# A change to a kernel

A Trainium2 kernel in Tile. Each change is traced through the code before it is run; then its result is given, and at the end why.

## The inputs

From the reference program:

~~~python
D_MODEL = 1024
BATCH = 1
SEQ = 512
DEPTH = 1
DEC_BATCH = 1
DEC_SEQ = 256
PAST_LEN = 128
D_MIX = D_MODEL
D_RG = D_MIX // 2
D_ML = D_MIX - D_RG
RG_BLOCKS = 8
RG_BW = D_RG // RG_BLOCKS
RG_C = 8.0
RG_CONV = 4
ML_HEADS = 4
ML_HD = D_ML // ML_HEADS
ML_CHUNK = 128
D_FF = 3 * D_MODEL
FFN_CONV = 3
N_GATE = 4 * ML_HEADS
N_IN = 2 * D_RG + 4 * D_ML + N_GATE
SPLITS = [D_RG, 2 * D_RG, 2 * D_RG + D_ML, 2 * D_RG + 2 * D_ML, 2 * D_RG + 3 * D_ML, 2 * D_RG + 4 * D_ML]
EPS = 1e-6
kernel_name = "hybrid_rglru_mlstm_bidir_encoder"
_drawn_inputs = setup_inputs
def setup_inputs(seed: int = 0) -> dict:
    key = jax.random.key(seed)
    ks = jax.random.split(key, 24)
    nrm = jax.random.normal
    f_base = jnp.linspace(3.0, 6.0, ML_HEADS)
    u = jax.random.uniform(ks[11], (DEPTH, 2, D_RG), minval=0.9, maxval=0.999)
    pa = u ** (1.0 / RG_C)
    return {
        "x_prompt": nrm(ks[0], (BATCH, SEQ, D_MODEL), jnp.float32),
        "x_sample": nrm(ks[1], (DEC_BATCH, DEC_SEQ, D_MODEL), jnp.float32),
        "norm1_g": 1.0 + 0.02 * nrm(ks[2], (DEPTH, D_MODEL)),
        "w_in": nrm(ks[3], (DEPTH, D_MODEL, N_IN)) * D_MODEL ** -0.5,
        "b_gates": 0.1 * nrm(ks[4], (DEPTH, 4, ML_HEADS)) + jnp.array([0.0, 1.0, 0.0, 1.0])[:, None] * f_base[None, :],
        "rg_conv_w": nrm(ks[5], (DEPTH, RG_CONV, D_RG)) * RG_CONV ** -0.5,
        "rg_conv_b": 0.01 * nrm(ks[6], (DEPTH, D_RG)),
        "rg_wa": nrm(ks[7], (DEPTH, 2, RG_BLOCKS, RG_BW, RG_BW)) * RG_BW ** -0.5,
        "rg_ba": 0.01 * nrm(ks[8], (DEPTH, 2, D_RG)),
        "rg_wx": nrm(ks[9], (DEPTH, 2, RG_BLOCKS, RG_BW, RG_BW)) * RG_BW ** -0.5,
        "rg_bx": 0.01 * nrm(ks[10], (DEPTH, 2, D_RG)),
        "rg_lambda": jnp.log(pa) - jnp.log1p(-pa),
        "ml_norm_g": 1.0 + 0.02 * nrm(ks[12], (DEPTH, D_ML)),
        "w_out": nrm(ks[13], (DEPTH, D_MIX, D_MODEL)) * D_MIX ** -0.5,
        "norm2_g": 1.0 + 0.02 * nrm(ks[14], (DEPTH, D_MODEL)),
        "w_up": nrm(ks[15], (DEPTH, D_MODEL, 2 * D_FF)) * D_MODEL ** -0.5,
        "ffn_conv_w": nrm(ks[16], (DEPTH, FFN_CONV, 2 * D_FF)) * FFN_CONV ** -0.5,
        "ffn_conv_b": 0.01 * nrm(ks[17], (DEPTH, 2 * D_FF)),
        "w_down": nrm(ks[18], (DEPTH, D_FF, D_MODEL)) * D_FF ** -0.5,
        "final_g": 1.0 + 0.02 * nrm(ks[19], (D_MODEL,)),
    }
def setup_inputs(seed=0):
    import zlib
    import numpy as np
    out = dict(_drawn_inputs(seed))
    spreads = {}
    factors = {'rg_ba': 64.0,
     'rg_bx': 64.0,
     'ml_norm_g': 7.636,
     'norm2_g': 4.007,
     'ffn_conv_b': 8.0,
     'final_g': 8.033,
     'rg_conv_b': 3.073}
    for name, (base, spread) in spreads.items():
        noise = np.random.default_rng([zlib.crc32(name.encode()), seed]).standard_normal(out[name].shape)
        drawn = base * np.exp(spread * noise) if base else spread * noise
        out[name] = __import__('jax').numpy.asarray(drawn.astype(out[name].dtype))
    for name, factor in factors.items():
        out[name] = (out[name] * factor).astype(out[name].dtype)
    return out
~~~

## The kernel

This version passes the check below. Parts that the changes do not touch are left out, as marked.

~~~python
from contextlib import ExitStack
import concourse.bass as bass
import concourse.tile as tile
from concourse import mybir
from concourse._compat import with_exitstack
from concourse.masks import make_identity
F32 = mybir.dt.float32
F32R = mybir.dt.float32r
I32 = mybir.dt.int32
AF = mybir.ActivationFunctionType
ALU = mybir.AluOpType
MUL, ADD, SUB, MAX, MIN = ALU.mult, ALU.add, ALU.subtract, ALU.max, ALU.min
P = 128
D = 1024
T1, T2 = 512, 256
NT = (T1 + T2) // P
NP = T1 + T2
HV = ((0, T1), (T1, NP))
EPS = 1e-6
SEQS = ((0, 4), (4, 6))
BIG = 1.0e30
HT = NP // 2
PTOK = (0, 3, 1, 4, 2, 5)
TAIL = 4
RG_W = (7.0, 4.0, 16.0)
ML_W = (2.0, 2.5, 2.0, 2.5)
LOOK = 2
@with_exitstack
def kernel_body(
    ctx: ExitStack,
    tc: tile.TileContext,
    x_tok: bass.AP,
    x_T: bass.AP,
    w_fm: bass.AP,
    w_first: bass.AP,
    w_tm: bass.AP,
    w_o: bass.AP,
    w_rg: bass.AP,
    w_out: bass.AP,
    w_up: bass.AP,
    w_down: bass.AP,
    g1: bass.AP,
    cols: bass.AP,
    b_gates: bass.AP,
    ml_g: bass.AP,
    g2: bass.AP,
    fin_g: bass.AP,
    out: bass.AP,
):
    nc = tc.nc
    V, A, G, PE = nc.vector, nc.scalar, nc.gpsimd, nc.tensor
    cst = ctx.enter_context(tc.tile_pool(name="cst", bufs=1))
    wpool = ctx.enter_context(tc.tile_pool(name="wpool", bufs=14))
    gran = ctx.enter_context(tc.tile_pool(name="gran", bufs=7))
    tiny = ctx.enter_context(tc.tile_pool(name="tiny", bufs=4))
    psb = ctx.enter_context(tc.tile_pool(name="psb", bufs=2, space=bass.MemoryType.PSUM))
    pss = ctx.enter_context(tc.tile_pool(name="pss", bufs=4, space=bass.MemoryType.PSUM))
    dram = ctx.enter_context(tc.tile_pool(name="dram", bufs=1, space=bass.MemoryType.DRAM))
    ctx.enter_context(tc.manual_schedule(engines={mybir.EngineType.PE, mybir.EngineType.SP}))
    def big_ps():
        return psb.tile([P, 1024], F32, tag="big", name="big")
    def sm_ps():
        return pss.tile([P, 512], F32, tag="sm", name="sm")
    def granule(name):
        return gran.tile([P, 4, NP], F32, tag="g", name=name)
    def r32(ap):
        return ap.bitcast(F32R)
    def wtile(name):
        return wpool.tile([P, 1056], F32, tag="u", name=name)
    def rawtile(name):
        return wpool.tile([P, 1056], F32, tag="raw", name=name, bufs=3)
    units = {}
    order = []
    def plan(key, src, n):
        order.append((key, src, n))
    issued = [0]
    def issue_to(i):
        while issued[0] < min(i, len(order)):
            key, src, n = order[issued[0]]
            issued[0] += 1
            if n is None:
                units[key] = src()
                continue
            raw = rawtile("w_raw")
            nc.sync.dma_start(raw[:, 0:n], src)
            if key[0] == "gw":
                t = wtile("w_gw")
                hi, lo = t[:, 0:n], t[:, 528 : 528 + n]
            else:
                hi, lo = wtile("w_hi")[:, 0:n], wtile("w_lo")[:, 0:n]
            A.activation(r32(hi), raw[:, 0:n], AF.Copy)
            G.tensor_tensor(r32(lo), raw[:, 0:n], hi, op=SUB)
            units[key] = (r32(hi), r32(lo))
    def unit(*key, look=LOOK):
        i = [o[0] for o in order].index(key)
        issue_to(i + 1 + look)
        return units.pop(key)
    plan(("v", 0, 0), w_tm[0, 0], 1056)
    plan(("v", 0, 1), w_tm[0, 1], 1056)
    plan(("gw", 0), w_rg[0], 512)
    plan(("gw", 1), w_rg[1], 512)
# ... lines 102 to 112 left out
    def up_set(j):
        g, v = rawtile("w_g"), rawtile("w_v")
        nc.sync.dma_start(g[:, 0:1024], w_up[j])
        nc.sync.dma_start(v[:, 0:1024], w_up[24 + j])
        a11, a12 = g[:, 0:512], g[:, 512:1024]
        a21, a22 = v[:, 0:512], v[:, 512:1024]
        st = wpool.tile([P, 1536], F32, tag="S", name="w_S", bufs=1)
        s2, s4, s3 = (st[:, 512 * i : 512 * i + 512] for i in range(3))
        gh, gl = wtile("w_gh"), wtile("w_gl")
        A.activation(r32(gh[:, 0:1024]), g[:, 0:1024], AF.Copy)
        G.tensor_tensor(r32(gl[:, 0:1024]), g[:, 0:1024], gh[:, 0:1024], op=SUB)
        V.tensor_tensor(s3, a11, a21, op=SUB)
        G.tensor_tensor(a21, a21, a22, op=ADD)
        V.tensor_tensor(s2, a21, a11, op=SUB)
        V.tensor_tensor(s4, a12, s2, op=SUB)
        sh, sl = wtile("w_sh"), wtile("w_sl")
        A.activation(r32(sh[:, 0:1024]), st[:, 0:1024], AF.Copy)
        G.tensor_tensor(r32(sl[:, 0:1024]), st[:, 0:1024], sh[:, 0:1024], op=SUB)
        vh, vl = wtile("w_vh"), wtile("w_vl")
        A.activation(r32(vh[:, 0:1024]), v[:, 0:1024], AF.Copy)
        G.tensor_tensor(r32(vl[:, 0:1024]), v[:, 0:1024], vh[:, 0:1024], op=SUB)
        s3t = wtile("w_s3")
        A.activation(r32(s3t[:, 0:512]), s3, AF.Copy)
        G.tensor_tensor(r32(s3t[:, 528:1040]), s3, s3t[:, 0:512], op=SUB)
        def half(h, l, i):
            return r32(h[:, 512 * i : 512 * i + 512]), r32(l[:, 512 * i : 512 * i + 512])
        return {1: half(gh, gl, 0), 2: half(gh, gl, 1), 6: half(sh, sl, 0), 3: half(sh, sl, 1),
                5: half(vh, vl, 0), 4: half(vh, vl, 1), 7: (r32(s3t[:, 0:512]), r32(s3t[:, 528:1040]))}
    for j in range(24):
        plan(("up", j), (lambda j=j: up_set(j)), None)
    for h in range(2):
        for k in range(24):
            plan(("down", h, k), w_down[k], 1024)
    def fm_mms(ps, wh, wl, xh, xl, first, last, halves=(0, 1)):
        seq = [(wh, xh), (wh, xl), (wl, xh)]
        for i, (w, x) in enumerate(seq):
            for hf in halves:
                lo, hi = HV[hf]
                dst = ps[hf][:, 0 : hi - lo] if isinstance(ps, tuple) else ps[:, lo:hi]
                PE.matmul(
                    dst,
                    lhsT=w,
                    rhs=x[:, lo:hi],
                    start=first and i == 0,
                    stop=last and i == 2,
                )
    g1c = cst.tile([P, 8], F32, name="g1c")
    nc.scalar.dma_start(g1c[:], g1)
    ones = cst.tile([P, P], F32, name="ones")
    V.memset(ones[:], 1.0)
    warm = sm_ps()
    for _ in range(8):
        PE.matmul(warm[:, 0:P], lhsT=ones[:], rhs=ones[:], start=True, stop=True)
    pre = cst.tile([P, 1], F32, name="pre")
    A.activation(pre[:], ones[:, 0:1], AF.Copy)
    x0, w0 = wtile("xraw"), rawtile("wraw")
    nc.sync.dma_start(x0[:, 0:T1], x_T[0, :, 0:T1])
    nc.sync.dma_start(w0[:, 0:P], w_first[0, :, 0:P])
    nc.sync.dma_start(x0[:, T1:NP], x_T[0, :, T1:NP])
    nc.sync.dma_start(w0[:, P:384], w_first[0, :, P:384])
    col = cst.tile([P, cols.shape[1]], F32, name="col")
    names = [("cw", 16), ("cb", 4), ("ba", 8), ("bx", 8), ("lam", 8), ("fw", 144), ("fb", 48)]
    off, cs = 0, {}
    for nm, n in names:
        cs[nm] = col[:, off : off + n]
        off += n
    bg = cst.tile([P, 16], F32, name="bg")
    ident = cst.tile([P, P], F32, name="ident")
    make_identity(nc, ident[:])
    tri, msk = [], []
    for d in range(2):
        sgn = 1 if d == 0 else -1
        t = cst.tile([P, P], F32, name=f"tri{d}")
        G.memset(t[:], 1.0)
        G.affine_select(t[:], t[:], pattern=[[sgn, P]], compare_op=ALU.is_ge, fill=0.0,
                        base=0, channel_multiplier=-sgn)
        tri.append(t)
        m = cst.tile([P, P], F32, name=f"msk{d}")
        G.memset(m[:], 0.0)
        G.affine_select(m[:], m[:], pattern=[[sgn, P]], compare_op=ALU.is_ge, fill=BIG,
                        base=0, channel_multiplier=-sgn)
        msk.append(m)
    def rsqrt(ss, n, inv, out_tile):
        x = tiny.tile([P, n], F32, tag="nx", name="nx")
        V.tensor_scalar(x[:], ss, inv, EPS, op0=MUL, op1=ADD)
        y = out_tile
        V.tensor_scalar(y.bitcast(I32), x[:].bitcast(I32), -0.5, float(0x5F3759DF), op0=MUL, op1=ADD)
        for _ in range(3):
            t = tiny.tile([P, n], F32, tag="nt", name="nt")
            V.tensor_tensor(t[:], y, y, op=MUL)
            V.scalar_tensor_tensor(t[:], t[:], -0.5, x[:], op0=MUL, op1=MUL)
            V.scalar_tensor_tensor(y, t[:], 1.5, y, op0=ADD, op1=MUL)
    def log1pexp_nabs(f, n):
        na = tiny.tile([P, n], F32, tag=f"l0{n}", name="na", bufs=1)
        V.tensor_scalar(na[:], f, -1.0, None, op0=MUL)
        V.tensor_tensor(na[:], na[:], f, op=MIN)
        y = tiny.tile([P, n], F32, tag=f"l1{n}", name="ly", bufs=1)
        A.activation(y[:], na[:], AF.Exp)
        w = tiny.tile([P, n], F32, tag=f"l2{n}", name="lw", bufs=1)
# ... lines 212 to 214 left out
        s = tiny.tile([P, n], F32, tag=f"l3{n}", name="ls", bufs=1)
# ... lines 216 to 225 left out
    def XH(k):
        return r32(xgh[k // 4][:, k % 4, :])
    def XL(k):
        return r32(xgl[k // 4][:, k % 4, :])
    ps3 = [big_ps(), big_ps(), (sm_ps(), sm_ps())]
    for k in range(8):
        if k:
            raww, raw = rawtile("wraw"), wtile("xraw")
            nc.sync.dma_start(raww[:, 0:384], w_first[k])
            nc.sync.dma_start(raw[:, 0:NP], x_T[k])
            if k == 2:
                nc.sync.dma_start(col[:], cols)
                nc.sync.dma_start(bg[:], b_gates.to_broadcast([P, 16]))
        else:
            raww, raw = w0, x0
        gk = g1c[:, k : k + 1]
        whl = wtile("whl")
        whi, wlo = whl[:, 0:384], whl[:, 512:896]
        xcuts, wcuts = (HV, ((0, P), (P, 384))) if k == 0 else (((0, NP),), ((0, 384),))
        for (a, b), (c, d) in zip(xcuts, wcuts):
            A.activation(XH(k)[:, a:b], raw[:, a:b], AF.Copy, scale=gk)
            if k:
                A.activation(r32(whi[:, c:d]), raww[:, c:d], AF.Copy)
            else:
                V.tensor_copy(r32(whi[:, c:d]), raww[:, c:d])
            V.scalar_tensor_tensor(XL(k)[:, a:b], raw[:, a:b], gk, xgh[k // 4][:, k % 4, a:b], op0=MUL, op1=SUB)
            G.tensor_tensor(r32(wlo[:, c:d]), raww[:, c:d], whi[:, c:d], op=SUB)
        A.activation(raw[:, 0:NP], raw[:, 0:NP], AF.Square)
        if k:
            V.tensor_tensor(x0[:, 0:NP], x0[:, 0:NP], raw[:, 0:NP], op=ADD)
        for m in range(3):
            if k == 7 and m == 1:
                sps = sm_ps()
                for t in range(NT):
                    PE.matmul(sps[:, t : t + 1], lhsT=x0[:, t * P : (t + 1) * P], rhs=ones[:, 0:1],
                              start=True, stop=True)
            w_ = [r32(t[:, m * P : (m + 1) * P]) for t in (whi, wlo)]
            fm_mms(ps3[m], *w_, XH(k), XL(k), k == 0, k == 7)
    issue_to(2)
    c4 = cst.tile([P, 8], F32, name="c4")
    c4m2 = cst.tile([P, 8], F32, name="c4m2")
    hba = cst.tile([P, 16], F32, name="hba")
    def rg_consts():
        L = log1pexp_nabs(cs["lam"], 8)
        V.tensor_scalar(c4[:], cs["lam"], -1.0, 0.0, op0=MUL, op1=MAX)
        V.tensor_tensor(c4[:], c4[:], L[:], op=ADD)
        V.tensor_scalar(c4m2[:], c4[:], -4.0, None, op0=MUL)
        V.tensor_scalar(c4[:], c4[:], 2.0, None, op0=MUL)
        V.tensor_scalar(hba[:, 0:8], cs["ba"], 0.5, None, op0=MUL)
        V.tensor_scalar(hba[:, 8:16], cs["bx"], 0.5, None, op0=MUL)
    rstd = cst.tile([P, NT], F32, name="rstd")
    rsqrt(sps[:, 0:NT], NT, 1.0 / D, rstd[:])
    rg_consts()
    rstdh = cst.tile([P, NT], F32, name="rstdh")
    V.tensor_scalar(rstdh[:], rstd[:], 0.5, None, op0=MUL)
    R = cst.tile([P, NP], F32, name="R")
# ... lines 282 to 285 left out
        live = True
# ... lines 287 to 302 left out
        for _ in f_stream:
            pass
    def fm_tile(m):
        hi, lo = unit("fm", m)
        ps = big_ps()
        for k in range(8):
            fm_mms(ps, hi[:, k * P : (k + 1) * P], lo[:, k * P : (k + 1) * P], XH(k), XL(k), k == 0, k == 7)
            if k < 7:
                yield 0.98
        return ps
    hs = granule("hs")
    rgstack = ExitStack()
    rgp = rgstack.enter_context(tc.tile_pool(name="rgp", bufs=11))
    def rtile(name):
        return rgp.tile([P, NP], F32, tag="rt", name=name)
    def parts(ps):
        if isinstance(ps, tuple):
            return tuple((lo, hi, p[:, 0 : hi - lo]) for (lo, hi), p in zip(HV, ps))
        return ((0, NP, ps[:, 0:NP]),)
    def rg_evac(i, ps):
        for lo, hi, p in parts(ps):
            V.tensor_tensor(hs[:, i, lo:hi], p, R[:, lo:hi], op=MUL)
    def rg_front(i):
        xs = hs[:, i, :]
# ... lines 327 to 340 left out
        hi, lo = gw
# ... lines 342 to 379 left out
    def rg_stream():
# ... lines 381 to 395 left out
        for i in range(4):
            xc, xh, xl = nxt
            gw = unit("gw", i)
            t2 = rgp.tile([P, 2, NP], F32, tag="t2", name="t2", bufs=2)
# ... lines 400 to 417 left out
    gt = cst.tile([P, NT, 16], F32, name="gt")
# ... lines 419 to 437 left out
    def dch(t, d):
        return t[:, 32 * d : 32 * d + 24].rearrange("p (c h) -> p c h", h=4)
    LF = cst.tile([P, 64], F32, name="LF")
    LI = cst.tile([P, 64], F32, name="LI")
    Bc = cst.tile([P, 64], F32, name="Bc")
    Ac = cst.tile([P, 64], F32, name="Ac")
    row = cst.tile([1, 64 * 4], F32, name="row")
    ML, DR, MP, BL = (row[:, 64 * i : 64 * i + 64] for i in range(4))
    AT = cst.tile([64, P], F32, name="AT")
    am = cst.tile([64, 1], F32, name="am")
    DEC = cst.tile([P, 64], F32, name="DEC")
    WG = cst.tile([P, 64], F32, name="WG")
    mcol = cst.tile([64, 1], F32, name="mcol")
    CM = cst.tile([64, P], F32, name="CM")
    WI = cst.tile([64, P], F32, name="WI")
    EM = cst.tile([P, 64], F32, name="EM")
    md = dram.tile([64, P], F32, name="md")
    wd = dram.tile([64, P], F32, name="wd")
    def rv(t, d, cl):
        t = dch(t, d)
        if len(cl) == 1:
            return t[:, cl[0], :]
        return t[:, cl[0] : cl[1] + 1 : cl[1] - cl[0], :]
    def gate_stream():
# ... lines 462 to 467 left out
        L = log1pexp_nabs(LF[:], 64)
# ... lines 469 to 499 left out
        V.tensor_tensor(DR, MP, ML, op=SUB)
# ... lines 501 to 521 left out
    mlp = {}
    mlstack = ExitStack()
    def stile(name):
        return mlp["p"].tile([P, 516], F32, tag="s", name=name)
    def hv(t):
        return t[:, 0:512].rearrange("p (h e) -> p h e", h=4)
    def ktok(c):
        if c in kts:
            return kts.pop(c)
        ps = sm_ps()
        for h in range(4):
            PE.transpose(ps[:, h * P : (h + 1) * P], kT[:, h, c * P : c * P + P], ident[:])
        kt = stile("ktok")
        A.activation(kt[:, 0:512], ps[:], AF.Copy)
        return kt
    def pair_ps(c, d):
        if d == 0 and c < 3:
            return sm_ps(), sm_ps(), None
        t = big_ps()
        return t[:, 0:512], t[:, 512:1024], t[:]
    def vweight(c, d):
        q0 = 32 * d + 4 * c
        vw = stile("vw")
        vwv = vw[:, 0:516].rearrange("p (h e) -> p h e", h=4)
        wg = WG[:, q0 : q0 + 4].rearrange("p (h o) -> p h o", o=1)
        G.tensor_tensor(vwv, v[c], wg.to_broadcast([P, 4, P + 1]), op=MUL)
        return vwv
# ... lines 549 to 574 left out
        G.tensor_tensor(hv(m), hv(m), mk.to_broadcast([P, 4, P]), op=ADD)
# ... lines 576 to 583 left out
    def scores(c, ms):
        sp = sm_ps()
        p0 = c * P
        for h in range(4):
            PE.matmul(sp[:, h * P : (h + 1) * P], lhsT=kT[:, h, p0 : p0 + P], rhs=qT[:, h, p0 : p0 + P],
                      start=True, stop=True)
        for m in ms:
            V.tensor_tensor(m[:, 0:512], m[:, 0:512], sp[:], op=MUL)
    def head_out(c, d, m, wq, C, hc):
        q0 = 32 * d + 4 * c
        nps = pair_ps(c, 0)
        for h in range(4):
            o = (h % 2) * (P + 1)
            PE.matmul(nps[h // 2][:, o : o + P + 1], lhsT=m[:, h * P : (h + 1) * P], rhs=v[c][:, h, :],
                      start=True, stop=C is None)
            if C is not None:
                PE.matmul(nps[h // 2][:, o : o + P + 1], lhsT=wq[:, h * P : (h + 1) * P],
                          rhs=C[:, h * 129 : h * 129 + 129], start=False, stop=True)
        rd = tiny.tile([P, 4], F32, tag="rd", name="rd")
        if nps[2] is None:
            nv = [nps[b][:, 0:258].rearrange("p (j e) -> p j e", j=2) for b in range(2)]
            for b in range(2):
                den = nv[b][:, :, P]
                V.tensor_tensor(rd[:, 2 * b : 2 * b + 2], den, EM[:, q0 + 2 * b : q0 + 2 * b + 2], op=MAX)
                V.scalar_tensor_tensor(rd[:, 2 * b : 2 * b + 2], den, -1.0, rd[:, 2 * b : 2 * b + 2], op0=MUL, op1=MAX)
        else:
            nv4 = nps[2].rearrange("p (b e) -> p b e", b=2)[:, :, 0:258].rearrange("p b (j e) -> p b j e", j=2)
            nv = [nv4[:, b] for b in range(2)]
# ... lines 612 to 617 left out
        for h in range(4):
            b, j = divmod(h, 2)
            dst = hc[:, h * P : (h + 1) * P]
            if d == 0:
                V.tensor_scalar(dst, nv[b][:, j, 0:P], rd[:, h : h + 1], None, op0=MUL)
            else:
                V.scalar_tensor_tensor(dst, nv[b][:, j, 0:P], rd[:, h : h + 1], dst, op0=MUL, op1=ADD)
    def head_norm(hc):
        mlg = mlp["g"]
        ssh = tiny.tile([P, 4], F32, tag="ssh", name="ssh")
        for h in range(4):
            j_ = tiny.tile([P, P], F32, tag="junk", name="junk", bufs=1)
            A.activation(j_[:], hc[:, h * P : (h + 1) * P], AF.Square, accum_out=ssh[:, h : h + 1])
        rs = tiny.tile([P, 4], F32, tag="rs", name="rs")
        rsqrt(ssh[:], 4, 1.0 / P, rs[:])
        for h in range(4):
            V.scalar_tensor_tensor(hc[:, h * P : (h + 1) * P], hc[:, h * P : (h + 1) * P], rs[:, h : h + 1],
                                   mlg[:, h * P : (h + 1) * P], op0=MUL, op1=MUL)
    def ml_stream():
        yield "rg"
        mlp["p"] = mlstack.enter_context(tc.tile_pool(name="ml", bufs=22))
        mlg = stile("mlg")
        mlp["g"] = mlg
        nc.scalar.dma_start(mlg[:, 0:512], ml_g.to_broadcast([P, 512]))
        V.tensor_scalar(mlg[:, 0:512], mlg[:, 0:512], 0.5, None, op0=MUL)
        yield "k"
        for s0, s1 in SEQS:
            C = None
            for c in range(s1 - 1, s0, -1):
# ... lines 647 to 651 left out
                C = state_step(c, 1, kt, vwv, C)
# ... lines 653 to 655 left out
        def prepare(c):
            upd = c not in (3, 5)
            return [weights_of(c, 0), weights_of(c, 1)], (vweight(c, 0) if upd else None)
        nxt = prepare(0)
        yield 1.0
# ... lines 661 to 664 left out
        for c in range(NT):
            if c in (0, 4):
                Cf = None
            cur, vwv = nxt
            hc = stile("h")
            if c + 1 < NT:
                nxt = prepare(c + 1)
            yield ML_W[2]
            head_out(c, 0, *cur[0], Cf, hc)
            yield ML_W[0]
            if vwv is not None:
                Cf = state_step(c, 0, kt, vwv, Cf)
            yield ML_W[1]
            head_out(c, 1, *cur[1], Cb.get(c), hc)
            if c + 1 < NT:
                if nxt[1] is not None:
                    kt = ktok(c + 1)
                scores(c + 1, [nxt[0][0][0], nxt[0][1][0]])
            head_norm(hc)
            hml.append(hc)
            done.add(f"h{c}")
            yield ML_W[3]
    def o_tile(c, j, us, tail):
        p0 = c * P
        ps = sm_ps()
        terms = [(k, i) for k in range(8) for i in range(3)]
        if tail:
            terms = [(k, 1) for k in range(8)] + [(k, i) for k in range(8) for i in (0, 2)]
        for n, (k, i) in enumerate(terms):
            hi, lo = us[k // 4]
            w = lo if i == 2 else hi
            x = XL(k) if i == 1 else XH(k)
            o = (k % 4) * 256
            PE.matmul(ps[:, 0:256], lhsT=x[:, p0 : p0 + P], rhs=w[:, o : o + 256], start=n == 0, stop=n == 23)
            if n == 11:
                yield 1.32
        ot = stile("ot")
        A.activation(ot[:, 0:256], ps[:, 0:256], AF.Tanh, scale=rstdh[:, c : c + 1])
        opend.append((c, j, ot))
        yield 1.32
    opend = []
    def fill_stream():
        yield from v_group(0)
        ps = yield from fm_tile(3)
# ... lines 709 to 725 left out
        for i in range(0, 4, 2):
            gg = []
            for j in range(2):
                ps = yield from fm_tile(12 + i + j)
                t = wtile("gg")
                V.tensor_tensor(t[:, 0:NP], ps[:, 0:NP], R[:], op=MUL)
                gg.append(t)
                yield 0.98
            for j in range(2):
                A.activation(gg[j][:, 0:NP], gg[j][:, 0:NP], AF.Gelu_apprx_tanh)
                V.tensor_tensor(hs[:, i + j, :], hs[:, i + j, :], gg[j][:, 0:NP], op=MUL)
        for j in range(2):
            us = [unit("o", 2 * j + i) for i in range(2)]
            for c in range(NT):
                while len(opend) >= 4:
                    yield None
                yield from o_tile(c, j, us, j == 1 and c == NT - 1)
    def main_stream():
        yield from rg_stream()
        yield from gate_stream()
        yield from ml_stream()
    def apply_ready():
        for e in list(opend):
            c, j, ot = e
            if f"h{c}" in done:
                dst = hml[c][:, 256 * j : 256 * j + 256]
                V.scalar_tensor_tensor(dst, ot[:, 0:256], 1.0, dst, op0=ADD, op1=MUL)
                opend.remove(e)
    def fill_with_apply():
        for cost in fill_stream():
            apply_ready()
            yield cost
# ... lines 758 to 760 left out
    for i in range(4):
        A.activation(r32(mh0[:, i, :]), hs[:, i, :], AF.Copy)
        V.tensor_tensor(r32(ml0[:, i, :]), hs[:, i, :], mh0[:, i, :], op=SUB)
    x2 = [[None, None] for _ in range(NT)]
    def evac(c, hf, ps):
        if x2[c][hf] is None:
            x2[c][hf] = stile("x2")
            nc.sync.dma_start(x2[c][hf][:, 0:512], x_tok[c, :, hf * 512 : hf * 512 + 512])
        xx = x2[c][hf][:, 0:512]
        V.tensor_tensor(xx, ps[:, 0:512], xx, op=ADD)
        return xx
    def tm_mms(ps, acts, units, hf, first=True, last=True):
        n = len(units)
        for k in range(n):
            (ah, al), (wh, wl) = acts[k], units[k]
            for i, (a, w) in enumerate(((ah, wh), (al, wh), (ah, wl))):
                PE.matmul(ps[:, 0:512], lhsT=a, rhs=w[:, hf * 512 : hf * 512 + 512],
                          start=first and k == 0 and i == 0, stop=last and k == n - 1 and i == 2)
    def square(c, i, xx, n):
        if i == 0:
            sums[c] = tiny.tile([P, 4], F32, tag="s2", name="s2")
        j_ = stile("sq")
        A.activation(j_[:, 0:n], xx, AF.Square, accum_out=sums[c][:, i : i + 1])
    sums = {}
    def tok_rstd(c):
        s2 = sums.pop(c)
        pre = tiny.tile([P, 3], F32, tag="pre", name="pre")
        V.tensor_scalar(pre[:, 0:1], s2[:, 0:1], 1.0 / D, EPS, op0=MUL, op1=ADD)
        last = s2[:, 1:2]
        rt = tiny.tile([P, 3], F32, tag="rt", name="rt")
        A.activation(rt[:, 0:1], last, AF.Sqrt, bias=pre[:, 0:1], scale=1.0 / D)
        V.tensor_scalar(pre[:, 2:3], last, 1.0 / D, pre[:, 0:1], op0=MUL, op1=ADD)
        V.tensor_scalar(pre[:, 2:3], pre[:, 2:3], -0.5, None, op0=MUL)
        V.reciprocal(rt[:, 1:2], rt[:, 0:1])
        V.scalar_tensor_tensor(rt[:, 2:3], rt[:, 1:2], rt[:, 1:2], pre[:, 2:3], op0=MUL, op1=MUL)
        V.scalar_tensor_tensor(rt[:, 0:1], rt[:, 2:3], 1.5, rt[:, 1:2], op0=ADD, op1=MUL)
        return rt[:, 0:1]
    for n in range(2):
        us = [unit("out", 2 * n + i) for i in range(2)]
        for c in range(NT):
            p0 = c * P
            acts = [(r32(mh0[:, 2 * n + i, p0 : p0 + P]), r32(ml0[:, 2 * n + i, p0 : p0 + P])) for i in range(2)]
            for hf in range(2):
                ps = sm_ps()
                tm_mms(ps, acts, us, hf)
                evac(c, hf, ps)
    x2d = dram.tile([NT, P, D], F32, name="x2d")
    HQ = {i: granule(f"hq{i}") for i in (1, 5, 3, 2, 7, 6, 4)}
    def quad(x):
        return x[:, 0:512].rearrange("p (k t) -> p k t", k=4)
    def put(i, o, x, eng):
        hi, lo = HQ[i][:, :, o : o + P], HQ[i][:, :, HT + o : HT + o + P]
        A.activation(r32(hi), quad(x), AF.Copy)
        eng.tensor_tensor(r32(lo), quad(x), hi, op=SUB)
    def mix_T(c):
        ps = sm_ps()
        for h in range(4):
            PE.transpose(ps[:, h * P : (h + 1) * P], hml[c][:, h * P : (h + 1) * P], ident[:])
        th, tl = stile("mth"), stile("mtl")
        A.activation(r32(th[:, 0:512]), ps[:], AF.Copy)
        V.tensor_tensor(r32(tl[:, 0:512]), ps[:], th[:, 0:512], op=SUB)
        return th, tl
    gb = rawtile("g2b")
    nc.sync.dma_start(gb[:, 0:D], g2.to_broadcast([P, D]))
    def norm2_front(c):
        rr = tok_rstd(c)
        xs = []
        for hf in range(2):
            xn = stile("xn")
            V.scalar_tensor_tensor(xn[:, 0:512], x2[c][hf][:, 0:512], rr, gb[:, hf * 512 : hf * 512 + 512],
                                   op0=MUL, op1=MUL)
            nc.sync.dma_start(x2d[c, :, hf * 512 : hf * 512 + 512], x2[c][hf][:, 0:512])
            xs.append(xn)
        return xs
    xq = {}
    def norm2_back(c, xs):
        got = []
        for hf in range(2):
            ps = sm_ps()
            for h in range(4):
                PE.transpose(ps[:, h * P : (h + 1) * P], xs[hf][:, h * P : (h + 1) * P], ident[:])
            x = stile("xq")
            if hf:
                V.tensor_copy(x[:, 0:512], ps[:])
            else:
                A.activation(x[:, 0:512], ps[:], AF.Copy)
            got.append(x)
        if c < 3:
            xq[c] = got
            put(1, c * P, got[0], G)
            put(2, c * P, got[1], G)
            return
        o = (c - 3) * P
        x11, x21 = xq.pop(c - 3)
        x12, x22 = got
        t = [stile("tq") for _ in range(4)]
        t1, t2, t3, t4 = (x[:, 0:512] for x in t)
        V.tensor_tensor(t1, x12[:, 0:512], x11[:, 0:512], op=SUB)
        put(5, o, t[0], V)
        V.tensor_tensor(t2, x22[:, 0:512], t1, op=SUB)
        put(6, o, t[1], V)
        G.tensor_tensor(t3, x22[:, 0:512], x12[:, 0:512], op=SUB)
        put(7, o, t[2], G)
        V.tensor_tensor(t4, x21[:, 0:512], t2, op=SUB)
        put(3, o, x22, G)
        put(4, o, t[3], V)
    us = [unit("out", 4 + i, look=1) for i in range(4)]
    mt = {PTOK[0]: mix_T(PTOK[0])}
    fr = {}
    for n, c in enumerate(PTOK):
        if n + 1 < NT:
            mt[PTOK[n + 1]] = mix_T(PTOK[n + 1])
        th, tl = mt.pop(c)
        acts = [(r32(th[:, i * P : i * P + P]), r32(tl[:, i * P : i * P + P])) for i in range(4)]
        for hf in range(2):
            ps = sm_ps()
            tm_mms(ps, acts, us, hf)
            square(c, hf, evac(c, hf, ps), 512)
        fr[c] = norm2_front(c)
        if n:
            norm2_back(PTOK[n - 1], fr.pop(PTOK[n - 1]))
    def prod(bank, w, i, first, a=0, b=HT):
        hq = HQ[i]
        seq = [(k, j) for k in range(4) for j in range(3)]
        for n, (k, j) in enumerate(seq):
            wt = w[i][1 if j == 2 else 0][:, k * P : k * P + P]
            off = HT if j == 1 else 0
            PE.matmul(bank[:, a:b], lhsT=wt, rhs=r32(hq[:, k, off + a : off + b]),
                      start=first and n == 0, stop=n == len(seq) - 1, skip_group_check=True)
    actd = dram.tile([24, P, NP], F32, name="actd")
    ffs = ExitStack()
    ffp = None
    def etile(name):
        return ffp.tile([P, HT], F32, tag="e", name=name)
    def vtile(name):
        return ffp.tile([P, NP], F32, tag="v", name=name, bufs=7)
    def banks(j):
        if j % 2 == 0:
            t = [big_ps(), big_ps()]
            return [t[i // 2][:, 512 * (i % 2) : 512 * (i % 2) + HT] for i in range(4)]
        return [sm_ps()[:, 0:HT] for _ in range(4)]
    def conv(x, m):
        fw, fb = cs["fw"], cs["fb"]
        t = vtile("cv")
        A.activation(t[:], x[:], AF.Identity, bias=fb[:, m : m + 1], scale=fw[:, 48 + m : 49 + m])
        for lo, hi in HV:
            V.scalar_tensor_tensor(t[:, lo + 1 : hi], x[:, lo : hi - 1], fw[:, m : m + 1], t[:, lo + 1 : hi],
                                   op0=MUL, op1=ADD)
            V.scalar_tensor_tensor(t[:, lo : hi - 1], x[:, lo + 1 : hi], fw[:, 96 + m : 97 + m], t[:, lo : hi - 1],
                                   op0=MUL, op1=ADD)
        return t
    spill = []
    def up_block(j, w, bk, begun=()):
        ba, bb, bc, bd = bk
        p1, q, wv = etile("p1"), etile("q"), etile("wv")
        gt_, vl_ = vtile("gt"), vtile("vl")
        def run(bank, i, first):
            if i not in begun:
                prod(bank, w, i, first)
        run(ba, 1, True)
        A.activation(p1[:], ba, AF.Copy)
        run(bd, 7, True)
        run(bb, 6, True)
        V.tensor_tensor(q[:], bb, p1[:], op=ADD)
        V.tensor_tensor(wv[:], bd, q[:], op=ADD)
        run(bc, 5, True)
        V.tensor_tensor(vl_[:, HT:NP], bc, wv[:], op=ADD)
        prod(ba, w, 2, False)
        A.activation(gt_[:, 0:HT], ba, AF.Copy)
        prod(bd, w, 4, False)
        V.tensor_tensor(vl_[:, 0:HT], bd, q[:], op=ADD)
        prod(bc, w, 3, False)
        V.tensor_tensor(gt_[:, HT:NP], bc, q[:], op=ADD)
        cv = conv(vl_, 24 + j)
        cg = conv(gt_, j)
        A.activation(cg[:], cg[:], AF.Gelu_apprx_tanh)
        V.tensor_tensor(cg[:], cg[:], cv[:], op=MUL)
        if spill:
            spill.pop()()
        spill.append(lambda: nc.sync.dma_start(actd[j], cg[:]))
    w0 = unit("up", 0, look=0)
    bk0 = banks(0)
    early = list(zip((0, 1, 2, 3), (1, 6, 5, 7)))
    for b, i in early:
        prod(bk0[b], w0, i, True, 0, 2 * P)
    norm2_back(PTOK[-1], fr.pop(PTOK[-1]))
    for b, i in early:
        prod(bk0[b], w0, i, False, 2 * P, HT)
    mlstack.close()
    ffp = ffs.enter_context(tc.tile_pool(name="ffp", bufs=7, reuse_waits="tile"))
    for j in range(24):
        w = unit("up", j, look=1) if j else w0
        if j == 0:
            issue_to([o[0] for o in order].index(("up", 1)) + 1)
        up_block(j, w, banks(j) if j else bk0, (1, 5, 6, 7) if j == 0 else ())
    spill.pop()()
    ffs.close()
    dp = ctx.enter_context(tc.tile_pool(name="dp", bufs=6, reuse_waits="tile"))
    mlp["p"] = dp
    fgb = rawtile("fgb")
    nc.sync.dma_start(fgb[:, 0:D], fin_g.to_broadcast([P, D]))
    def final(c, ps):
        z = None
        for hf in range(2):
            xx = x2[c][hf][:, 0:512]
            V.tensor_tensor(xx, ps[hf], xx, op=ADD)
            square(c, hf, xx, 512)
            if hf == 0:
                z = stile("z")[:, 0:512]
                G.tensor_tensor(z, xx, fgb[:, 0:512], op=MUL)
        rr = tok_rstd(c)
        V.scalar_tensor_tensor(xx, xx, rr, fgb[:, 512:1024], op0=MUL, op1=MUL)
        A.activation(z, z, AF.Copy, scale=rr)
        nc.scalar.dma_start(out[c, :, 0:512], z)
        nc.sync.dma_start(out[c, :, 512:1024], xx)
    def load_act(h, k):
        t = dp.tile([P, HT], F32, tag="ar", name="a_raw", bufs=5)
        nc.sync.dma_start(t[:], actd[k, :, h * HT : h * HT + HT])
        ah = dp.tile([P, HT], F32, tag="ah", name="a_hi", bufs=6)
        al = dp.tile([P, HT], F32, tag="al", name="a_lo", bufs=6)
        A.activation(r32(ah[:]), t[:], AF.Copy)
        V.tensor_tensor(r32(al[:]), t[:], ah[:], op=SUB)
        return ah, al
    acts = {}
    aorder = [(h, k) for h in range(2) for k in range(24)]
    def act(h, k):
        i = aorder.index((h, k))
        for key in aorder[i : i + 4]:
            if key not in acts and key[0] * 24 + key[1] > act.top:
                acts[key] = load_act(*key)
                act.top = key[0] * 24 + key[1]
        return acts.pop((h, k))
    act.top = -1
    for h in range(2):
        xr = granule("xr")[:].rearrange("p a b -> p (a b)")
        for c in range(3):
            for hf in range(2):
                x2[3 * h + c][hf] = xr[:, 1024 * c + 512 * hf : 1024 * c + 512 * hf + 512]
        bk = []
        for c in range(3):
            if c == (2 if h == 0 else 0):
                bk.append((sm_ps()[:, 0:512], sm_ps()[:, 0:512]))
            else:
                t = big_ps()
                bk.append((t[:, 0:512], t[:, 512:1024]))
        def mms(a, u, c, hf, k):
            (ah, al), (wh, wl) = a, u
            for i, (x, w) in enumerate(((ah, wh), (al, wh), (ah, wl))):
                PE.matmul(bk[c][hf], lhsT=r32(x[:, c * P : c * P + P]), rhs=w[:, hf * 512 : hf * 512 + 512],
                          start=k == 0 and i == 0, stop=k == 23 and i == 2)
        for k in range(24 - TAIL):
            a = act(h, k)
            u = unit("down", h, k)
            for c in range(3):
                for hf in range(2):
                    mms(a, u, c, hf, k)
            if k == 12:
                for c in range(3):
                    for hf in range(2):
                        nc.sync.dma_start(x2[3 * h + c][hf][:, 0:512], x2d[3 * h + c, :, hf * 512 : hf * 512 + 512])
        rest = [(act(h, k), unit("down", h, k), k) for k in range(24 - TAIL, 24)]
        for c in range(3):
            for hf in range(2):
                for a, u, k in rest:
                    mms(a, u, c, hf, k)
            final(3 * h + c, bk[c])
def _pack(inputs):
    import numpy as np
    g = {k: np.asarray(v) for k, v in inputs.items()}
    x = np.concatenate([g["x_prompt"].reshape(T1, D), g["x_sample"].reshape(T2, D)], 0)
    def fm(w):
        n = w.shape[1] // P
        return w.reshape(8, P, n, P).transpose(2, 1, 0, 3).reshape(n, P, 8 * P)
    w_in = g["w_in"][0]
    rg, gate, q, k, v, o, gt = np.split(w_in, [512, 1024, 1536, 2048, 2560, 3072], axis=1)
    w_fm = fm(np.concatenate([rg, q, k, gate], 1))
    w_tm = np.zeros((2, 2, P, 4 * 264), w_in.dtype)
    for j in range(2):
        a = np.concatenate([v[:, 256 * j : 256 * j + 256], gt[:, 8 * j : 8 * j + 8]], 1)
        w_tm[j] = a.reshape(2, 4, P, 264).transpose(0, 2, 1, 3).reshape(2, P, 4 * 264)
    w_o = o.reshape(2, 4, P, 2, 256).transpose(3, 0, 2, 1, 4).reshape(4, P, 1024)
    wr = np.zeros((4, P, 2, 2, P), w_in.dtype)
    for j, nm in enumerate(("rg_wa", "rg_wx")):
        w = g[nm][0]
        for d in range(2):
            for b in range(8):
                i, s = divmod(b, 2)
                wr[i, 64 * s : 64 * s + 64, d, j, 64 * s : 64 * s + 64] = w[d, b]
    w_rg = wr.reshape(4, P, 512)
    def ch(a):
        return np.asarray(a).reshape(-1, P).T
    cols = np.concatenate(
        [ch(g["rg_conv_w"][0]), ch(g["rg_conv_b"][0]), ch(g["rg_ba"][0]), ch(g["rg_bx"][0]),
         ch(g["rg_lambda"][0]), ch(g["ffn_conv_w"][0]), ch(g["ffn_conv_b"][0])], 1)
    return {
        "x_tok": x.reshape(NT, P, D),
        "x_T": x.T.reshape(8, P, NP),
        "w_fm": w_fm,
        "w_first": np.ascontiguousarray(rg[:, 0:384]).reshape(8, P, 384),
        "w_tm": w_tm,
        "w_o": w_o,
        "w_rg": w_rg,
        "w_out": g["w_out"][0].reshape(8, P, D),
        "w_up": fm(g["w_up"][0]),
        "w_down": g["w_down"][0].reshape(24, P, D),
        "g1": ch(g["norm1_g"][0]),
        "cols": cols,
        "b_gates": g["b_gates"].reshape(1, 16),
        "ml_g": g["ml_norm_g"].reshape(1, 512),
        "g2": g["norm2_g"].reshape(1, D),
        "fin_g": g["final_g"].reshape(1, D),
    }
def kernel(**inputs):
# ... lines 1074 to 1077 left out
    from concourse.bass_utils import run_bass_kernel_spmd as _run
    nc = _bacc.Bacc("TRN2", target_bir_lowering=False, num_devices=1,
                     dynamic_dma_scratch_size=1024)
    arrays, args = {}, []
    for name, a in _pack(inputs).items():
        a = _np.ascontiguousarray(a)
        arrays[f"in_{name}_dram"] = a
        args.append(nc.dram_tensor(f"in_{name}_dram", a.shape, _mybir.dt.from_np(a.dtype), kind="ExternalInput").ap())
    args.append(nc.dram_tensor("out_0_dram", (NT, P, D), F32, kind="ExternalOutput").ap())
# ... lines 1087 to 1092 left out
~~~

## The check

Each version is built for the chip and then run in the instruction-level simulator with its race detector on. The run must end, and the outputs must be finite and agree with the reference within bounds. A version can fail by a data race, a semaphore race, a deadlock, NaN or inf, wrong values, a read of memory that it has not written, or a refusal by the build. The simulator fills memory that was never written with NaN and refuses most reads of bytes that still belong to an earlier tile. Tile gives a tile its slot at its first write; tiles of one tag take their slots in the order in which the code first writes them, while other ready work may be reordered; a deadlock over slots is found when the kernel is built. The race detector takes semaphore waits and drains, with what follows from them, as order. Queue order serves between TensorE's matmuls and transposes, except in the row-tile case below; on another engine it does not order a compute instruction's write after an earlier compute instruction's read, whatever the distance. It also counts as data races, when nothing orders them, two engines on one PSUM bank and 32-partition quadrant, reads included; two matmuls from different row tiles of one tiling mode into one bank and quadrant; and two Pool instructions in which different Q7 cores both read or both write the same 16 partitions, the cores being counted from each operand's start partition. A wait on an engine's compute instruction covers its earlier compute instructions. Most reads of SBUF or PSUM bytes last written under another tensor's name are refused, padding included.

## Change 1, to the kernel above

~~~diff
--- before.py
+++ after.py
@@ -53,8 +53,9 @@
     wpool = ctx.enter_context(tc.tile_pool(name="wpool", bufs=14))
     gran = ctx.enter_context(tc.tile_pool(name="gran", bufs=7))
     tiny = ctx.enter_context(tc.tile_pool(name="tiny", bufs=4))
-    psb = ctx.enter_context(tc.tile_pool(name="psb", bufs=2, space=bass.MemoryType.PSUM))
-    pss = ctx.enter_context(tc.tile_pool(name="pss", bufs=4, space=bass.MemoryType.PSUM))
+    pstack = ExitStack()
+    psb = pstack.enter_context(tc.tile_pool(name="psb", bufs=2, space=bass.MemoryType.PSUM))
+    pss = pstack.enter_context(tc.tile_pool(name="pss", bufs=4, space=bass.MemoryType.PSUM))
     dram = ctx.enter_context(tc.tile_pool(name="dram", bufs=1, space=bass.MemoryType.DRAM))
     ctx.enter_context(tc.manual_schedule(engines={mybir.EngineType.PE, mybir.EngineType.SP}))
     def big_ps():
@@ -89,7 +90,7 @@
             else:
                 hi, lo = wtile("w_hi")[:, 0:n], wtile("w_lo")[:, 0:n]
             A.activation(r32(hi), raw[:, 0:n], AF.Copy)
-            G.tensor_tensor(r32(lo), raw[:, 0:n], hi, op=SUB)
+            (V if key[0] == "down" else G).tensor_tensor(r32(lo), raw[:, 0:n], hi, op=SUB)
             units[key] = (r32(hi), r32(lo))
     def unit(*key, look=LOOK):
         i = [o[0] for o in order].index(key)
@@ -776,10 +777,9 @@
             for i, (a, w) in enumerate(((ah, wh), (al, wh), (ah, wl))):
                 PE.matmul(ps[:, 0:512], lhsT=a, rhs=w[:, hf * 512 : hf * 512 + 512],
                           start=first and k == 0 and i == 0, stop=last and k == n - 1 and i == 2)
-    def square(c, i, xx, n):
+    def square(c, i, xx, n, j_):
         if i == 0:
             sums[c] = tiny.tile([P, 4], F32, tag="s2", name="s2")
-        j_ = stile("sq")
         A.activation(j_[:, 0:n], xx, AF.Square, accum_out=sums[c][:, i : i + 1])
     sums = {}
     def tok_rstd(c):
@@ -833,10 +833,10 @@
             xs.append(xn)
         return xs
     xq = {}
-    def norm2_back(c, xs):
+    def norm2_back(c, xs, new_ps=sm_ps):
         got = []
         for hf in range(2):
-            ps = sm_ps()
+            ps = new_ps()
             for h in range(4):
                 PE.transpose(ps[:, h * P : (h + 1) * P], xs[hf][:, h * P : (h + 1) * P], ident[:])
             x = stile("xq")
@@ -875,7 +875,7 @@
         for hf in range(2):
             ps = sm_ps()
             tm_mms(ps, acts, us, hf)
-            square(c, hf, evac(c, hf, ps), 512)
+            square(c, hf, evac(c, hf, ps), 512, stile("sq"))
         fr[c] = norm2_front(c)
         if n:
             norm2_back(PTOK[n - 1], fr.pop(PTOK[n - 1]))
@@ -892,38 +892,38 @@
     ffp = None
     def etile(name):
         return ffp.tile([P, HT], F32, tag="e", name=name)
-    def vtile(name):
-        return ffp.tile([P, NP], F32, tag="v", name=name, bufs=7)
-    def banks(j):
-        if j % 2 == 0:
-            t = [big_ps(), big_ps()]
-            return [t[i // 2][:, 512 * (i % 2) : 512 * (i % 2) + HT] for i in range(4)]
-        return [sm_ps()[:, 0:HT] for _ in range(4)]
-    def conv(x, m):
+    def vtile(name, bufs=5):
+        return ffp.tile([P, NP], F32, tag="v", name=name, bufs=bufs)
+    pstack.close()
+    ps8 = ctx.enter_context(tc.tile_pool(name="ps8", bufs=5, space=bass.MemoryType.PSUM, reuse_waits="tile"))
+    def bank():
+        return ps8.tile([P, 512], F32, tag="b", name="b")
+    def conv(x, m, lo, hi):
         fw, fb = cs["fw"], cs["fb"]
-        t = vtile("cv")
-        A.activation(t[:], x[:], AF.Identity, bias=fb[:, m : m + 1], scale=fw[:, 48 + m : 49 + m])
-        for lo, hi in HV:
-            V.scalar_tensor_tensor(t[:, lo + 1 : hi], x[:, lo : hi - 1], fw[:, m : m + 1], t[:, lo + 1 : hi],
-                                   op0=MUL, op1=ADD)
-            V.scalar_tensor_tensor(t[:, lo : hi - 1], x[:, lo + 1 : hi], fw[:, 96 + m : 97 + m], t[:, lo : hi - 1],
-                                   op0=MUL, op1=ADD)
-        return t
+        t, n = ps8.tile([P, 512], F32, tag="c", name="cv", bufs=3), hi - lo
+        A.activation(t[:, 0:n], x[:, lo:hi], AF.Identity, bias=fb[:, m : m + 1], scale=fw[:, 48 + m : 49 + m])
+        V.scalar_tensor_tensor(t[:, 1:n], x[:, lo : hi - 1], fw[:, m : m + 1], t[:, 1:n], op0=MUL, op1=ADD)
+        V.scalar_tensor_tensor(t[:, 0 : n - 1], x[:, lo + 1 : hi], fw[:, 96 + m : 97 + m], t[:, 0 : n - 1],
+                               op0=MUL, op1=ADD)
+        return t[:, 0:n]
     spill = []
-    def up_block(j, w, bk, begun=()):
-        ba, bb, bc, bd = bk
+    def up_block(j, w, begun=None):
+        begun = begun or {}
         p1, q, wv = etile("p1"), etile("q"), etile("wv")
         gt_, vl_ = vtile("gt"), vtile("vl")
-        def run(bank, i, first):
-            if i not in begun:
-                prod(bank, w, i, first)
-        run(ba, 1, True)
+        def run(i):
+            if i in begun:
+                return begun[i][:, 0:HT]
+            t = bank()[:, 0:HT]
+            prod(t, w, i, True)
+            return t
+        ba = run(1)
         A.activation(p1[:], ba, AF.Copy)
-        run(bd, 7, True)
-        run(bb, 6, True)
+        bd = run(7)
+        bb = run(6)
         V.tensor_tensor(q[:], bb, p1[:], op=ADD)
         V.tensor_tensor(wv[:], bd, q[:], op=ADD)
-        run(bc, 5, True)
+        bc = run(5)
         V.tensor_tensor(vl_[:, HT:NP], bc, wv[:], op=ADD)
         prod(ba, w, 2, False)
         A.activation(gt_[:, 0:HT], ba, AF.Copy)
@@ -931,32 +931,50 @@
         V.tensor_tensor(vl_[:, 0:HT], bd, q[:], op=ADD)
         prod(bc, w, 3, False)
         V.tensor_tensor(gt_[:, HT:NP], bc, q[:], op=ADD)
-        cv = conv(vl_, 24 + j)
-        cg = conv(gt_, j)
-        A.activation(cg[:], cg[:], AF.Gelu_apprx_tanh)
-        V.tensor_tensor(cg[:], cg[:], cv[:], op=MUL)
+        cg, a_ = vtile("cg"), vtile("a")
+        for lo, hi in HV:
+            tg = conv(gt_, j, lo, hi)
+            A.activation(cg[:, lo:hi], tg, AF.Gelu_apprx_tanh)
+            tv = conv(vl_, 24 + j, lo, hi)
+            V.tensor_tensor(a_[:, lo:hi], tv, cg[:, lo:hi], op=MUL)
         if spill:
-            spill.pop()()
-        spill.append(lambda: nc.sync.dma_start(actd[j], cg[:]))
+            spill.pop()(nc.sync)
+        spill.append(lambda eng: eng.dma_start(actd[j], a_[:]))
     w0 = unit("up", 0, look=0)
-    bk0 = banks(0)
-    early = list(zip((0, 1, 2, 3), (1, 6, 5, 7)))
-    for b, i in early:
-        prod(bk0[b], w0, i, True, 0, 2 * P)
-    norm2_back(PTOK[-1], fr.pop(PTOK[-1]))
-    for b, i in early:
-        prod(bk0[b], w0, i, False, 2 * P, HT)
+    bk0 = {i: bank() for i in (1, 6, 5, 7)}
+    for i in (1, 6, 5, 7):
+        prod(bk0[i], w0, i, True, 0, 2 * P)
+    norm2_back(PTOK[-1], fr.pop(PTOK[-1]), lambda: ps8.tile([P, 512], F32, tag="c", name="tr", bufs=3))
+    for i in (1, 6, 5, 7):
+        prod(bk0[i], w0, i, False, 2 * P, HT)
     mlstack.close()
-    ffp = ffs.enter_context(tc.tile_pool(name="ffp", bufs=7, reuse_waits="tile"))
+    ffp = ffs.enter_context(tc.tile_pool(name="ffp", bufs=6, reuse_waits="tile"))
+    def load_act(h, k):
+        t = ffp.tile([P, HT], F32, tag="ar", name="a_raw", bufs=5)
+        nc.sync.dma_start(t[:], actd[k, :, h * HT : h * HT + HT])
+        ah = ffp.tile([P, HT], F32, tag="ah", name="a_hi", bufs=3)
+        al = ffp.tile([P, HT], F32, tag="al", name="a_lo", bufs=3)
+        A.activation(r32(ah[:]), t[:], AF.Copy)
+        V.tensor_tensor(r32(al[:]), t[:], ah[:], op=SUB)
+        return ah, al
+    acts = {}
+    aorder = [(h, k) for h in range(2) for k in range(24)]
+    atop = [0]
+    def act_to(i):
+        while atop[0] < min(i, 48):
+            acts[aorder[atop[0]]] = load_act(*aorder[atop[0]])
+            atop[0] += 1
+    def act(h, k):
+        act_to(aorder.index((h, k)) + 3)
+        return acts.pop((h, k))
     for j in range(24):
-        w = unit("up", j, look=1) if j else w0
+        w = unit("up", j, look=1 if j < 23 else 0) if j else w0
         if j == 0:
             issue_to([o[0] for o in order].index(("up", 1)) + 1)
-        up_block(j, w, banks(j) if j else bk0, (1, 5, 6, 7) if j == 0 else ())
-    spill.pop()()
-    ffs.close()
-    dp = ctx.enter_context(tc.tile_pool(name="dp", bufs=6, reuse_waits="tile"))
-    mlp["p"] = dp
+        up_block(j, w, bk0 if j == 0 else None)
+    act_to(3)
+    issue_to([o[0] for o in order].index(("down", 0, 2)))
+    spill.pop()(nc.scalar)
     fgb = rawtile("fgb")
     nc.sync.dma_start(fgb[:, 0:D], fin_g.to_broadcast([P, D]))
     def final(c, ps):
@@ -964,45 +982,25 @@
         for hf in range(2):
             xx = x2[c][hf][:, 0:512]
             V.tensor_tensor(xx, ps[hf], xx, op=ADD)
-            square(c, hf, xx, 512)
+            square(c, hf, xx, 512, vtile("sq"))
             if hf == 0:
-                z = stile("z")[:, 0:512]
+                z = vtile("z")[:, 0:512]
                 G.tensor_tensor(z, xx, fgb[:, 0:512], op=MUL)
         rr = tok_rstd(c)
         V.scalar_tensor_tensor(xx, xx, rr, fgb[:, 512:1024], op0=MUL, op1=MUL)
         A.activation(z, z, AF.Copy, scale=rr)
         nc.scalar.dma_start(out[c, :, 0:512], z)
         nc.sync.dma_start(out[c, :, 512:1024], xx)
-    def load_act(h, k):
-        t = dp.tile([P, HT], F32, tag="ar", name="a_raw", bufs=5)
-        nc.sync.dma_start(t[:], actd[k, :, h * HT : h * HT + HT])
-        ah = dp.tile([P, HT], F32, tag="ah", name="a_hi", bufs=6)
-        al = dp.tile([P, HT], F32, tag="al", name="a_lo", bufs=6)
-        A.activation(r32(ah[:]), t[:], AF.Copy)
-        V.tensor_tensor(r32(al[:]), t[:], ah[:], op=SUB)
-        return ah, al
-    acts = {}
-    aorder = [(h, k) for h in range(2) for k in range(24)]
-    def act(h, k):
-        i = aorder.index((h, k))
-        for key in aorder[i : i + 4]:
-            if key not in acts and key[0] * 24 + key[1] > act.top:
-                acts[key] = load_act(*key)
-                act.top = key[0] * 24 + key[1]
-        return acts.pop((h, k))
-    act.top = -1
+    nb = [0]
+    def down_bank():
+        nb[0] += 1
+        return ps8.tile([P, 512], F32, tag="b" if nb[0] % 8 < 5 else "c", name="d", bufs=5 if nb[0] % 8 < 5 else 3)
     for h in range(2):
         xr = granule("xr")[:].rearrange("p a b -> p (a b)")
         for c in range(3):
             for hf in range(2):
                 x2[3 * h + c][hf] = xr[:, 1024 * c + 512 * hf : 1024 * c + 512 * hf + 512]
-        bk = []
-        for c in range(3):
-            if c == (2 if h == 0 else 0):
-                bk.append((sm_ps()[:, 0:512], sm_ps()[:, 0:512]))
-            else:
-                t = big_ps()
-                bk.append((t[:, 0:512], t[:, 512:1024]))
+        bk = [[down_bank(), down_bank()] for _ in range(3)]
         def mms(a, u, c, hf, k):
             (ah, al), (wh, wl) = a, u
             for i, (x, w) in enumerate(((ah, wh), (al, wh), (ah, wl))):
@@ -1024,6 +1022,7 @@
                 for a, u, k in rest:
                     mms(a, u, c, hf, k)
             final(3 * h + c, bk[c])
+    ffs.close()
 def _pack(inputs):
     import numpy as np
     g = {k: np.asarray(v) for k, v in inputs.items()}
~~~

### Trace

1. The hunks, in order.
- `psb` (2 × 2 banks) and `pss` (4 × 1 bank) move into `pstack`.
- The `lo` split of "down" units moves from GpSimd to VectorE.
- `square` takes its junk tile as an argument; `norm2_back` takes a PSUM allocator; the norm2 caller passes `stile("sq")`.
- `pstack.close()`; new PSUM pool `ps8`, tag "b" 5 slots, tag "c" 3 slots; `vtile` tag "v" 7 → 5 slots; `conv` works per sequence into a "c" PSUM tile; `up_block` takes banks one by one and adds `cg`, `a_`.
- `bk0` from "b"; the last `norm2_back` transposes into "c"; `ffp` tag "e" 7 → 6; `load_act` moves into `ffp` ("ar" 5, "ah" 3, "al" 3), look-ahead 2; the last spill is issued on ScalarE; `dp` goes.
- `final` uses `vtile`; `down_bank` mixes "b" and "c"; `ffs.close()` moves to the end.

2. PSUM space and hand-over. `ps8` needs 5 + 3 = 8 banks, the whole PSUM, and opens after `pstack.close()` frees 4 + 4. The last users of `pss` are the `evac` of c = 5 and `norm2_back(2)`, both traced before the close. `norm2_back(5)` no longer calls `sm_ps`. Each `ps8` tile is one bank, so live tiles never share one.

3. Is the pool order intact? The new opening order is cst, wpool, gran, tiny, psb, pss, dram, rgp, ml, ps8, ffp. `pstack.close()` runs with `dram` and `ml` still open, and `mlstack.close()` runs with `ps8` open. Within each memory the order stays last-in first-out: PSUM closes pss, psb, then opens ps8; SBUF closes ml, then opens ffp, which closes before `ctx` unwinds. A rule across memories is not stated in the printed lines.

4. First block, j = 0. `bk0` takes 4 of 5 "b" slots. `prod(bk0[i], w0, i, True, 0, 256)` starts each bank. `prod(..., False, 256, 384)` follows without `start`. The Trainium skill, "PSUM — Partial Sum Buffer", states that a first matmul clears the written bits of the whole bank and that a later matmul overwrites where a bit is clear. Columns 256 to 384 are therefore overwritten once, then accumulated. The two "tr" tiles sit in other banks, so their transposes clear nothing of `bk0`. They are read by one engine each (`A.activation` for hf = 0, `V.tensor_copy` for hf = 1) and free their slots.

5. Tag "b" in the up loop. From j = 1 on, block j writes ba, bd, bb, bc in that order. Can a write need a slot whose release lies behind it on TensorE?
- j = 1: ba takes the fifth slot. bd needs any slot of block 0; bb(0) was last read by `V.tensor_tensor(q[:], bb, p1[:])`, with all block 0 matmuls earlier in the queue.
- j = 12 and j = 23: at most four tiles of the block are live, and every reader of block j−1 depends on no matmul later than block j−1.
No cycle forms. `prod(ba, w, 2, False)` accumulates after ScalarE's read into `p1`; both are accesses to one tile, which Tile orders.

6. `conv` in PSUM. ScalarE writes `t[:, 0:n]` in fp32, n = 512 then 256, within one bank. The Vector lines have `x` in SBUF and `t` as the only PSUM tensor input, which that PSUM page allows, with 4-byte writes. Indices: for (0, 512), `t[:, 1:512]` pairs with `x[:, 0:511]` and `t[:, 0:511]` with `x[:, 1:512]`. For (512, 768), `t[:, 1:256]` pairs with `x[:, 512:767]` and `t[:, 0:255]` with `x[:, 513:768]`. These equal the old shifts. `tg` is read by the Gelu into `cg[:, lo:hi]`; the product `tv * cg` has one PSUM input and fills all 768 columns of `a_` over both trips. Four "c" tiles per block run through three slots: the fourth needs tg(first half), released by the first Gelu, which waits on nothing later.

7. Do stale bits matter when TensorE later uses "c" banks? The down groups begin with `start=k == 0 and i == 0` over all 512 columns and 128 partitions, so old conv data is overwritten.

8. Tag "v", five slots. First-write order per block is vl_, gt_, cg, a_. The tile a_(j−1) lives until its spill, traced at the end of block j. Live at the write of a_(j): a_(j−1), vl_, gt_, cg, a_(j), exactly 5. The SP queue keeps code order, so the spill of a_(j−1) sits behind the DMAs of `up_set(j+1)`, traced at `unit("up", j, look=1)`, and ahead of those of `up_set(j+2)`. Block j+1 needs vl_ and gt_ slots, which come from vl_, gt_ and cg of block j once its conv ends. Its cg takes the third; its a_ needs a_(j−1) spilled, and that DMA precedes `up_set(j+2)` on SP. The count closes with no spare slot.

9. DRAM `actd`. `act_to(3)` loads (0,0), (0,1), (0,2), spilled in blocks 1 to 3. `spill.pop()(nc.scalar)` writes `actd[23]` before load (0,23) is traced at `act(0, 21)`. Every read follows its write in code.

10. Tags "ah" and "al", three slots, with `rest` holding k = 20 to 23 together. `act(h, k)` traces loads up to k + 2. In the main loop, matmuls of k need ah(k); ah(k+2) shares three slots with k and k+1, which is enough. In the tail, `rest` is built first, then for c = 0, hf = 0 the loop runs `mms` for k = 20, 21, 22, 23. The matmul for k = 23 reads ah(0,23). Tiles of the tag are first written in code order, so ah(0,20), ah(0,21), ah(0,22) hold the three slots when ah(0,23) asks for one. ah(0,20) is also read by `mms(a, u, c, hf, 20)` for c = 0, hf = 1 and for c = 1 and 2. Those matmuls come after the k = 23 matmul of (c = 0, hf = 0), and `tc.manual_schedule(engines={PE, SP})` keeps TensorE in code order. So TensorE waits on ah(0,23), ah(0,23) waits for a slot, and the slot waits on later TensorE instructions. The same holds for "al". `TAIL = 4` fitted the old six slots and does not fit three. This cycle exists on every schedule.

11. `down_bank`. For nb = 1 to 6 the tags are b, b, b, b, c, c. For nb = 7 to 12 the remainders are 7, 0, 1, 2, 3, 4: c, then five b. At h = 1, (c0, hf0) takes the third "c", (c0, hf1) the fifth "b", and the rest wait for `final(0)` and `final(1)`, whose matmuls are earlier. No further cycle arises here.

12. SBUF space of `ffp`, per partition: "e" 6 × 1536 = 9216, "v" 5 × 3072 = 15360, "ar" 7680, "ah" and "al" 9216, total 41472 bytes. The closed `ml` pool held at least 22 × 2064 = 45408, so it fits.

13. Remaining lines. The Vector `lo` subtraction reads `raw` and `hi` in SBUF, both from partition 0, and writes float32r as other Vector lines do with `XL`. In `final`, `sq`, `z`, `sq` use 3 of 5 "v" slots, each written before it is read.

14. Weighing. Steps 2 to 9 and 11 to 13 close, step 3 with some doubt about pool order across memories. Step 10 gives a certain slot cycle: four live tail tiles in three "ah" and "al" slots under a fixed TensorE order. The forecast is a deadlock over slots, reported when the kernel is built.

Verdict before the run: it deadlocks (chance of passing: 3 in 100).

### Result

The version deadlocked.

~~~text
DeadlockException: Deadlock detected!
Tile a_hi_8024 (needed by I-8026, InstActivation from kernel.py::957) is waiting for a slot of tag 'ah' of pool 'ffp' (bufs=3); all of that tag's slots are held by a_hi_7952, a_hi_7982, a_hi_8012.
If the tiles on a line above must be live at the same time, raise bufs= for their tag or give some of them another tag.
  line 1086, in kernel: with _tile.TileContext(nc) as tc:
~~~

## Trying a fix

Step 10 found this: a_hi_8024 is ah(0,23), and a_hi_7952, a_hi_7982 and a_hi_8012 are ah(0,20) to ah(0,22) on the three slots of tag 'ah'. A repair can supply four slots; tag "al" needs the same, and the freed SBUF lets `TAIL = 4` stay.

~~~diff
--- before.py
+++ after.py
@@ -953,6 +953,6 @@
         t = ffp.tile([P, HT], F32, tag="ar", name="a_raw", bufs=5)
         nc.sync.dma_start(t[:], actd[k, :, h * HT : h * HT + HT])
-        ah = ffp.tile([P, HT], F32, tag="ah", name="a_hi", bufs=3)
-        al = ffp.tile([P, HT], F32, tag="al", name="a_lo", bufs=3)
+        ah = ffp.tile([P, HT], F32, tag="ah", name="a_hi", bufs=4)
+        al = ffp.tile([P, HT], F32, tag="al", name="a_lo", bufs=4)
         A.activation(r32(ah[:]), t[:], AF.Copy)
         V.tensor_tensor(r32(al[:]), t[:], ah[:], op=SUB)
~~~

Tiles 20 to 23 now fit together. The prefetched pairs (1,0) and (1,1) wait for the c = 2, hf = 1 matmuls of k = 20 and 21, which need neither. `ffp` grows from 41472 to 44544 bytes, below the at least 45408 of `ml`. The tail also needs at most twelve of fourteen "u" slots. A fault in the second half or in the PSUM hand-over could still show, but the recount finds none. Chance of passing: 88 in 100.

The patched version passed the check.

The run confirms that four slots for "ah" and "al" close the cycle and that the larger `ffp` builds; the patched version was not run on a chip. The patch cures the fault, adds no ordering and keeps the whole change except the count of three, which becomes four and stays below the original six, for 3072 bytes more per partition than the changed version. By the code `TAIL = 3` would be another place to mend.

## Why change 1 failed

The deciding rule is in the message: tiles that must be live at the same time need as many slots. That the tail needs them together comes from the code: each of the six (c, hf) groups reads every tile in `rest`, and `tc.manual_schedule` keeps TensorE in that order. The original kernel has the same tail, protected by `bufs=6` on both tags.

On a chip. The build stops while the instructions are being ordered, so no program exists and nothing reaches a chip.

The trace in hindsight. Step 10 decided it, and it holds. Its identical claim for "al" is not in the message; "al" alone was not run, and the patched version raises both tags. Step 3 left a doubt about pool closing order across memories; the patched version keeps `pstack.close()` and `ps8` and passes, which settles that doubt for this check. It also keeps five "v" slots and `down_bank`, in line with steps 8 and 11. Step 12's 41472 bytes recount correctly; the patched version makes it 44544, still below the 45408 used as the bound.

To carry over. When a change lowers `bufs` for a tag, or keeps more of its tiles live at once, count the tiles of that tag that one loop keeps live together, including tail loops that gather several steps and reuse each tile across output groups. Under a fixed TensorE order that count must not exceed the slots.
